# A change to a kernel

A Trainium2 kernel in Tile for eight cores. Each change is traced through the code before it is run; then its result is given, and at the end why.

## The inputs

From the reference program:

~~~python
D_MODEL = 1024
BATCH = 1
SEQ = 1024
DEPTH = 1
DIFF_HEADS = 4
DIFF_HEAD_DIM = 64
DIFF_VAL_DIM = 2 * DIFF_HEAD_DIM
RET_HEADS = 4
RET_KEY_DIM = 64
RET_VAL_DIM = 128
D_FF = 256 * ((8 * D_MODEL // 3 + 255) // 256)
CONV_WIDTH = 3
Q_BLOCK = 128
RET_CHUNK = 128
NORM_EPS = 1e-6
SUBLN_EPS = 1e-5
SPLIT_SIZES = (
    DIFF_HEADS * DIFF_HEAD_DIM,
    DIFF_HEADS * DIFF_HEAD_DIM,
    DIFF_HEADS * DIFF_HEAD_DIM,
    DIFF_HEADS * DIFF_HEAD_DIM,
    DIFF_HEADS * DIFF_VAL_DIM,
    RET_HEADS * RET_KEY_DIM,
    RET_HEADS * RET_KEY_DIM,
    RET_HEADS * RET_VAL_DIM,
    RET_HEADS * RET_VAL_DIM,
    D_MODEL,
    D_MODEL,
)
D_IN = sum(SPLIT_SIZES)
kernel_name = 'hybrid_diffattn_retention_convffn'
_drawn_inputs = setup_float32
def setup_float32(seed: int = 0) -> dict:
    key = jax.random.key(0)
    ks = jax.random.split(key, 20)
    L, D, F = DEPTH, D_MODEL, D_FF
    nrm = lambda k, shape, fan: jax.random.normal(k, shape, jnp.float32) * (fan ** -0.5)
    gain = lambda k, shape: 1.0 + 0.02 * jax.random.normal(k, shape, jnp.float32)
    return {
        'x': jax.random.normal(ks[0], (BATCH, SEQ, D), jnp.float32),
        'g_mix': gain(ks[1], (L, D)),
        'w_in': nrm(ks[2], (L, D, D_IN), D),
        'lam_q1': 0.1 * jax.random.normal(ks[3], (L, DIFF_HEAD_DIM), jnp.float32),
        'lam_k1': 0.1 * jax.random.normal(ks[4], (L, DIFF_HEAD_DIM), jnp.float32),
        'lam_q2': 0.1 * jax.random.normal(ks[5], (L, DIFF_HEAD_DIM), jnp.float32),
        'lam_k2': 0.1 * jax.random.normal(ks[6], (L, DIFF_HEAD_DIM), jnp.float32),
        'g_diff_sub': gain(ks[7], (L, DIFF_VAL_DIM)),
        'w_diff_proj': nrm(ks[8], (L, DIFF_HEADS * DIFF_VAL_DIM, D), DIFF_HEADS * DIFF_VAL_DIM),
        'w_ret_proj': nrm(ks[9], (L, RET_HEADS * RET_VAL_DIM, D), RET_HEADS * RET_VAL_DIM),
        'w_out': nrm(ks[10], (L, D, D), D),
        'g_ffn': gain(ks[11], (L, D)),
        'w_up': nrm(ks[12], (L, D, 2 * F), D),
        'conv_w': nrm(ks[13], (L, CONV_WIDTH, 2 * F), CONV_WIDTH),
        'conv_b': 0.01 * jax.random.normal(ks[14], (L, 2 * F), jnp.float32),
        'w_down': nrm(ks[15], (L, F, D), F),
        'g_final': gain(ks[16], (D,)),
    }
def setup_float32(seed=0):
    import zlib
    import numpy as np
    out = dict(_drawn_inputs(seed))
    spreads = {}
    factors = {'lam_q1': 4.679,
     'lam_k1': 3.392,
     'lam_q2': 8.0,
     'g_diff_sub': 6.256,
     'g_ffn': 4.07,
     'conv_b': 8.0,
     'g_final': 2.861}
    for name, (base, spread) in spreads.items():
        noise = np.random.default_rng([zlib.crc32(name.encode()), seed]).standard_normal(out[name].shape)
        drawn = base * np.exp(spread * noise) if base else spread * noise
        out[name] = __import__('jax').numpy.asarray(drawn.astype(out[name].dtype))
    for name, factor in factors.items():
        out[name] = (out[name] * factor).astype(out[name].dtype)
    return out
def setup_inputs():
    return {k: jnp.asarray(v).astype(jnp.bfloat16) for k, v in setup_float32(0).items()}
~~~

## The kernel

This version passes the check below. Parts that the changes do not touch are left out, as marked.

~~~python
import math
from contextlib import ExitStack
import numpy as np
from concourse import bass, mybir
from concourse.bass import Dst, Src
from concourse.bass import RemoteDMATransfer as Transfer
from concourse.libnrt import get_dma_mask_from_physical, logical_to_physical_core_id
from concourse.masks import make_identity
BF = mybir.dt.bfloat16
F32 = mybir.dt.float32
ACT = mybir.ActivationFunctionType
ALU = mybir.AluOpType
ENG = mybir.EngineType
GROUPS = [list(range(8))]
F = 2816
FH = F // 2
NF = FH // 128
LAM_INIT = 0.8 - 0.6 * math.exp(-0.3 * 0)
BIG = 1.0e30
K = 1024
SYNC = mybir.DependencyInfo(mybir.DependencyClass.Sync, mybir.DependencyReason.DATA)
def input_shard_spec():
    return {"w_down": (None, "hbm", None)}
def core_table():
    t = np.zeros((8, 8), np.float32)
    for r in range(8):
        h, p = r // 2, r % 2
        shift = 128.0 * (2 * p - 1)
        lg = math.log(1.0 - 2.0 ** (-5.0 - h))
        t[r, :6] = shift, -shift, -(2.0 ** (-8.0 * (h + 1.0) / 4)), lg, lg * shift, 1.0e6 * (1 - p)
    return t
def phys(arm, r):
    return logical_to_physical_core_id(
        arm.logical - arm.logical % 8 + r, arm.node_id_4, trn_type="TRN2"
    )
def engines(arm, r, n=16):
    m = get_dma_mask_from_physical(arm.pa.phys, phys(arm, r))
    return sum(1 << e for e in [e for e in range(16) if m >> e & 1][:n])
def split_engines(arm, ranks, per):
    taken, out = 0, {}
    for r in sorted(ranks, key=lambda r: (bin(engines(arm, r)).count("1"), r)):
        free = engines(arm, r) & ~taken
        mine = [e for e in range(16) if free >> e & 1][:per]
        assert len(mine) == per
        out[r] = sum(1 << e for e in mine)
        taken |= out[r]
    return out
def kernel(tc, ins, outs):
    nc = tc.nc
    PE, DVE, SC, GP = nc.tensor, nc.vector, nc.scalar, nc.gpsimd
    x = ins["x"][0]
    out = outs[0][0]
    pid = nc.sync.partition_id()
    h = nc.sync.snap(pid // 2)
    p = nc.sync.snap(pid % 2)
    ctx = ExitStack()
    with ctx:
        cons = ctx.enter_context(tc.sbuf_pool(name="cons", bufs=1))
        big = ctx.enter_context(tc.sbuf_pool(name="big", bufs=1))
        def at(shape, name, off):
            return big.tile(shape, BF, name=name, offset=off)
        wg = at([128, 8, 2, 512], "wg", 0)
        wdr = at([128, 2, 4, 512], "wdr", 16 * K)
        wo = at([128, 8, 1024], "wo", 24 * K)
        FG = [(0, 3), (3, 6), (6, 9), (9, 11)]
        wup, o = [], 40 * K
        for a, b in FG:
            wup.append(at([128, 8, 2, (b - a) * 128], f"wup{a}", o))
            o += 4 * K * (b - a)
        xall = at([128, 8, 1024], "xall", o)
        o += 16 * K
        wqk = at([128, 8, 4, 64], "wqk", o)
        wkr = at([128, 8, 2, 64], "wkr", o + 4 * K)
        wV = at([128, 3, 8, 128], "wV", o + 6 * K)
        o_early = o
        xo = [None] + [xall[:, i, :] for i in range(1, 4)]
        xT = xall[:, 4:8, :].rearrange("q a n -> q (a n)").rearrange("q (k n) -> q k n", k=8)
        fin = xall
        scal = cons.tile([128, 8], F32, name="scal")
        ident = cons.tile([128, 128], BF, name="ident")
        onesf = cons.tile([128, 128], F32, name="onesf")
        nhalf = cons.tile([128, 8], F32, name="nhalf")
        gtile = cons.tile([128, 128], BF, name="gtile")
        gT = cons.tile([128, 16], F32, name="gT")
        gfin = cons.tile([128, 1024], BF, name="gfin")
        gsub = cons.tile([128, 128], BF, name="gsub")
        lams = cons.tile([128, 4, 64], BF, name="lams")
        lamn = cons.tile([128, 1], F32, name="lamn")
        ctile = cons.tile([128, 128], BF, name="ctile")
        cT = cons.tile([128, 88], F32, name="cT")
        xm = cons.tile([128, 2, 1024], BF, name="xm")
        xTm = cons.tile([128, 8, 2, 128], BF, name="xTm")
        pk = cons.tile([128, 2048], BF, name="pk")
        par = cons.tile([128, 2048], BF, name="par")
        bias = cons.tile([128, 2, 512], F32, name="bias")
        dec = cons.tile([128, 2, 512], F32, name="dec")
        recv = cons.tile([128, 2, 4, 2, 128], BF, name="recv")
        mpar = cons.tile([128, 4, 128], BF, name="mpar")
        h2cat = cons.tile([128, 8, 260], BF, name="h2cat")
        halo = cons.tile([128, 2, 8, 2], BF, name="halo")
        zhalo = cons.tile([128, 8, 2], BF, name="zhalo")
        prt = cons.tile([128, 1024], BF, name="prt")
        x2 = cons.tile([128, 1024], F32, name="x2")
        xo[0] = x2[:, 0:512].bitcast(BF)
        gmix = h2cat[:].rearrange("q k n -> q (k n)")[:, 0:1024]
        table = nc.inline_tensor(core_table(), name="core_table")
        coll = ctx.enter_context(
            tc.collective(
                replica_groups=GROUPS,
                shared_outs=[
                    t[:] for t in (par, recv, mpar, h2cat, halo, prt, fin)
                ],
                sems=16,
            )
        )
        s_k, s_va, s_rv, s_a, s_r, s_m, s_h2, s_halo, s_p = coll.sems[:9]
        s_f = (None,) + tuple(coll.sems[9:16])
        late = ExitStack()
        att = late.enter_context(tc.sbuf_pool(name="att", bufs=1))
        ps = late.enter_context(tc.psum_pool(name="ps", bufs=2))
        S2 = lambda: ps.tile([128, 2, 512], F32, name="S2")
        A1 = lambda: ps.tile([128, 512], F32, name="a1")
        TR = lambda: ps.tile([128, 8, 128], BF, name="tr")
        TO = lambda: ps.tile([128, 512], F32, name="tr")
        def send(fn):
            for arm in tc.SwitchCoreId([ENG.Pool], n=128):
                fn(arm, arm.logical % 8)
        def to_partner(dst, src, sem):
            send(
                lambda arm, r: coll.remote_dma(
                    dst, src, remote_sem=sem, pid=phys(arm, r ^ 1) % 8,
                    routing_id=arm.pa.rid, dma_engine_mask=engines(arm, r ^ 1),
                )
            )
            coll.wait_inc(sem, 16, acquire=[dst])
        ctx.enter_context(
            tc.manual_schedule(
                engines={ENG.PE, ENG.DVE, ENG.Activation, ENG.Pool, ENG.SP}
            )
        )
        wk = ins["w_in"][0].rearrange("(k q) n -> q k n", q=128)
        recent = []
        later = []
        def ld(dst, src, depth=5):
            d = nc.sync.dma_start(out=dst, in_=src)
            if len(recent) >= depth:
                tc.add_manual_dep(d.ins, recent[-depth].ins.name, SYNC, reason="pace")
            recent.append(d)
            if later:
                sd, ss = later.pop(0)
                nc.sync.dma_start(out=sd, in_=ss)
        nc.scalar.dma_start(
            out=gtile[0:8, :], in_=ins["g_mix"][0].rearrange("(k q) -> k q", q=128)
# ... lines 154 to 157 left out
        def load_x(i):
            ld(xo[i], x[bass.ds(p * 128 + i * 256, 128), :])
        def load_w(dst, base, n, depth=5):
            ld(dst, wk[:, :, bass.ds(h * n + base, n)], depth)
# ... lines 162 to 170 left out
        for j, n in enumerate(("lam_q1", "lam_k1", "lam_q2", "lam_k2")):
            later.append((lams[:, j, :], ins[n][0:1, :].to_broadcast([128, 64])))
        later.append((gsub[:], ins["g_diff_sub"][0:1, :].to_broadcast([128, 128])))
        for j in range(3):
            for g in range(2):
                later.append((
                    ctile[22 * j + 11 * g : 22 * j + 11 * g + 11, :],
                    ins["conv_w"][0, j, bass.ds(p * FH + g * F, FH)].rearrange(
                        "(f q) -> f q", q=128
                    ),
                ))
        for g in range(2):
            later.append((
                ctile[66 + 11 * g : 77 + 11 * g, :],
                ins["conv_b"][0, bass.ds(p * FH + g * F, FH)].rearrange("(f q) -> f q", q=128),
            ))
        load_w(wV[:, 0], 1024, 128)
        load_w(wkr[:, :, 0, :], 1536, 64)
        load_w(wkr[:, :, 1, :], 1792, 64)
        ld(xm[:, 1, :], x[bass.ds(pid * 128, 128), :], 2)
        ld(xm[:, 0, :], x[bass.ds(h * 256 + 128 - p * 128, 128), :], 2)
        ld(gmix[:], ins["g_mix"][0:1, :].to_broadcast([128, 1024]), 2)
        load_w(wV[:, 1], 2048, 128, 2)
        load_w(wV[:, 2], 2560, 128, 3)
        for g in (1, 0):
            for k in range(0, 8, 2):
                ld(
                    wg[:, k : k + 2, g, :],
                    wk[:, k : k + 2, bass.ds(p * 512 + 3072 + 1024 * g, 512)], 3,
                )
        for z, n in ((1, "w_ret_proj"), (0, "w_diff_proj")):
            v = ins[n][0].rearrange("(k q) n -> q k n", q=128)
            for k in (0, 2):
                ld(wdr[:, z, k : k + 2, :], v[:, k : k + 2, bass.ds(p * 512, 512)], 3)
        ld(gfin[:], ins["g_final"][:].unsqueeze(0).to_broadcast([128, 1024]), 3)
        for half in range(2):
            off = p * 512 if half == 0 else 512 - p * 512
            v = ins["w_out"][0][bass.ds(off, 512), :].rearrange("(k q) n -> q k n", q=128)
            for k in range(4):
                ld(wo[:, 4 * half + k, :], v[:, k, :], 3)
        wuv = ins["w_up"][0].rearrange("(k q) n -> q k n", q=128)
        for gi, (a, b) in enumerate(FG):
            for g in range(2):
                for k in range(0, 8, 2):
                    ld(
                        wup[gi][:, k : k + 2, g, :],
                        wuv[:, k : k + 2, bass.ds(p * FH + g * F + a * 128, (b - a) * 128)],
                        3 if gi < 2 else 2,
                    )
        warm = pk[:, 0:512]
        DVE.memset(warm, 0.0)
        wps = S2()
        for _ in range(8):
            PE.matmul(wps[:, 0, :], warm[:, 0:128], warm, start=True, stop=True)
        make_identity(nc, ident[:])
        GP.memset(nhalf[:], -0.5)
        dist = att.tile([128, 2, 512], F32, name="sb", bufs=2)
        GP.iota(
            dist[:], pattern=[[0, 2], [-256, 4], [-1, 128]], base=768, channel_multiplier=1,
            allow_small_or_imprecise_dtypes=True,
        )
        GP.memset(pk[64:128, 1024:1536], 0.0)
        GP.memset(zhalo[:], 0.0)
        GP.iota(
            dec[:], pattern=[[0, 2], [256, 4], [1, 128]], base=0, channel_multiplier=-1,
            allow_small_or_imprecise_dtypes=True,
        )
        GP.tensor_scalar(onesf[:], dec[:, 0, 0:128], 0.0, 1.0e6, ALU.is_lt, ALU.mult)
        GP.tensor_tensor(dec[:, 0, 0:128], dec[:, 0, 0:128], onesf[:], ALU.add)
        GP.tensor_scalar(dec[:, 1, 0:128], dec[:, 1, 0:128], scal[:, 5:6], None, ALU.add)
        GP.memset(onesf[:], 1.0)
        gps = ps.tile([128, 128], BF, name="tr")
        PE.transpose(gps[:, 0:16], gtile[0:16, :], ident[0:16, 0:16])
        DVE.tensor_copy(gT[:], gps[:, 0:16])
        def gTb(j):
            return gT[:, j : j + 4].unsqueeze(2).to_broadcast([128, 4, 128])
        DVE.tensor_scalar(dist[:, 1, :], dist[:, 1, :], scal[:, 0:1], None, ALU.add)
        msk = att.tile([128, 2, 512], F32, name="sb", bufs=2)
        DVE.tensor_scalar(msk[:], dist[:], 0.0, -BIG, ALU.is_lt, ALU.mult)
        junk = att.tile([128, 1024], BF, name="junk")
        def rstd(dst, mean, eps, extra=None):
            ms = att.tile([128, 4], F32, name="ms", bufs=4)
            c = mean.shape[-1]
            GP.tensor_scalar(ms[:, :c], mean, 1.0, eps, ALU.mult, ALU.add)
            if extra is not None:
                GP.tensor_tensor(ms[:, :c], ms[:, :c], extra, ALU.add)
            GP.tensor_tensor(dst, ms[:, :c], nhalf[:, :c], ALU.pow)
        r4 = att.tile([128, 4], F32, name="r4")
        r4h = att.tile([128, 4], F32, name="r4h")
        ss4 = att.tile([128, 4], F32, name="ss4")
        diag = att.tile([128, 4, 128], F32, name="A", bufs=2)
        RB = att.tile([128, 512], F32, name="RB")
# ... lines 263 to 279 left out
        def kmm(i):
            for k in range(8):
                PE.matmul(
                    kps[:, i * 128 : (i + 1) * 128] if i < 3 else last[:, 0, 0:128],
                    wqkf[:, k, 128:256],
                    xT[:, k, i * 128 : (i + 1) * 128], start=(k == 0), stop=(k == 7),
                )
        def mkdiag(i):
            DVE.tensor_scalar(diag[:, i, :], ident[:], r4[:, i : i + 1], None, ALU.mult)
        def rmm(i):
            t = Rps[:, 0, i * 128 : (i + 1) * 128] if i < 3 else qps[:, 0:128]
            PE.matmul(t, onesf[:], diag[:, i, :], start=True, stop=True)
        def rcopy(a, b):
            src = Rps[:, 0, 0:384] if b < 4 else qps[:, 0:128]
            SC.copy(RB[:, a * 128 : b * 128], src)
        def kevac(a, b):
            s = slice(a * 128, b * 128)
            src = kps[:, 0:384] if b < 4 else last[:, 0, 0:128]
            DVE.scalar_tensor_tensor(pk[:, s], src, 0.125, RB[:, s], ALU.mult, ALU.mult)
# ... lines 299 to 315 left out
        qT = att.tile([128, 512], BF, name="qT")
        qrT = att.tile([64, 512], BF, name="qrT")
# ... lines 318 to 324 left out
        def rows(ps_t, s, blocks):
            for i in blocks:
                for k in range(8):
                    PE.matmul(
                        ps_t[:, i * 128 : (i + 1) * 128], xT[:, k, i * 128 : (i + 1) * 128],
                        wV[:, s, k, :], start=(k == 0), stop=(k == 7),
                    )
        def row_evac(dst, ps_t, r):
            for i in range(4):
                sl = slice(i * 128, (i + 1) * 128)
                SC.activation(dst[:, sl], ps_t[:, sl], ACT.Copy, scale=r[:, i : i + 1])
        kv = (pk, par)
        VA, KR, VR = 512, 1024, 1536
        sp, P, sums, es, Am, aTs, oT, ans = {}, {}, {}, {}, {}, {}, {}, {}
        def s_mm(i, s):
            n = (i + 1) * 128
            if i:
                sp[i, s] = S2()[:]
            else:
                if s == 0:
                    sp["both"] = S2()
                sp[i, s] = sp["both"][:, s, 0:256].rearrange("q (c n) -> q c n", c=2)
            for c in range(2):
                PE.matmul(
                    sp[i, s][:, c, 0:n], qT[64 * s : 64 * s + 64, i * 128 : (i + 1) * 128],
                    kv[c][64 * s : 64 * s + 64, 0:n], start=True, stop=True,
                )
        def s_max(i, s):
            n = (i + 1) * 128
            sb = att.tile([128, 2, 512], F32, name="sb", bufs=2)
            nmx = att.tile([128, 1], F32, name="nmx", bufs=4)
            DVE.tensor_tensor_reduce(
                out=sb[:, :, 0:n], in0=sp[i, s][:, :, 0:n], in1=bias[:, :, 512 - n : 512],
                scale=-1.0, scalar=3.0e38, op0=ALU.add, op1=ALU.min, accum_out=nmx[:],
            )
            sp[i, s] = sb, nmx
        def s_exp(i, s):
            n = (i + 1) * 128
            sb, nmx = sp[i, s]
            if s == 0:
                sums[i] = att.tile([128, 2], F32, name="sums", bufs=3)
            P[i, s] = att.tile([128, 2, 512], BF, name=f"P{s}", bufs=2)
            SC.activation(
                P[i, s][:, :, 0:n], sb[:, :, 0:n], ACT.Exp, bias=nmx[:], scale=-1.0,
                accum_out=sums[i][:, s : s + 1],
            )
        def s_mix(i):
            n = (i + 1) * 128
            rc = att.tile([128, 1], F32, name="rc", bufs=2)
            ncf = att.tile([128, 1], F32, name="ncf", bufs=2)
            es[i] = att.tile([128, 1], F32, name="es", bufs=3)
            DVE.reciprocal(rc[:], sums[i][:, 1:2])
            DVE.tensor_scalar(ncf[:], sums[i][:, 0:1], lamn[:], rc[:], ALU.mult, ALU.mult)
            DVE.tensor_scalar(
                es[i][:], sums[i][:, 0:1], sums[i][:, 0:1], 1e-5, ALU.mult, ALU.mult
            )
            Am[i] = att.tile([128, 2, 512], BF, name="A", bufs=2)
            p2 = P[i, 1][:, :, 0:n]
            DVE.tensor_scalar(p2, p2, ncf[:], None, ALU.mult)
            DVE.tensor_tensor(Am[i][:, :, 0:n], p2, P[i, 0][:, :, 0:n], ALU.add)
        def a_t(i):
            m = 2 * (i + 1)
            t = TR()
            aTs[i] = aT = att.tile([128, 8, 128], BF, name="aT", bufs=2)
            for mm in range(m):
                c, j = divmod(mm, i + 1)
                PE.transpose(t[:, mm, :], Am[i][:, c, j * 128 : (j + 1) * 128], ident[:])
            SC.copy(aT[:, 0:m, :], t[:, 0:m, :])
        def a_v(i):
            m = 2 * (i + 1)
            oT[i] = o = TO()
            for mm in range(m):
                c, j = divmod(mm, i + 1)
                PE.matmul(
                    o[:, 0:128], aTs[i][:, mm, :], kv[c][:, VA + j * 128 : VA + (j + 1) * 128],
                    start=(mm == 0), stop=(mm == m - 1),
                )
            sq = att.tile([128, 1], F32, name="dsq", bufs=2)
            rn = att.tile([128, 1], F32, name="drn", bufs=2)
            ans[i] = rn
            SC.activation(
                junk[:, 0:128], o[:, 0:128], ACT.Square, scale=128.0 ** -0.5, accum_out=sq[:]
            )
            GP.tensor_tensor(rn[:], sq[:], es[i][:], ALU.add)
            GP.tensor_tensor(rn[:], rn[:], nhalf[:, 0:1], ALU.pow)
        def a_norm(i):
            an = att.tile([128, 128], BF, name="an", bufs=2)
            DVE.scalar_tensor_tensor(
                an[:], oT[i][:, 0:128], ans[i][:], gsub[:], ALU.mult, ALU.mult
            )
            t = TR()
            PE.transpose(t[:, 0, :], an[:], ident[:])
            ant = att.tile([128, 128], BF, name="ant", bufs=2)
            SC.copy(ant[:], t[:, 0, :])
            def go(arm, r):
                hh, pp = r // 2, r % 2
                coll.remote_dma_fused(
                    [
                        Transfer(
                            dma_engine_mask=engines(arm, 2 * i, 8),
                            srcs=[Src(ant[:])],
                            dsts=[
                                Dst(
                                    recv[:, 0, hh, slot, :], rid=arm.pa.rid,
                                    pnc=phys(arm, q) % 8, write_sem=s_a.sem,
                                )
                                for slot, q in ((1, 2 * i + pp), (0, 2 * i + 1 - pp))
                            ],
                        )
                    ]
                )
            send(go)
        rp = att.tile([128, 4, 2, 512], BF, name="scr")
        rsp = {}
        def r_mm(j):
            w = (4 - j) * 128
            rsp[j] = t = S2()
            for c in range(2):
                PE.matmul(
                    t[:, c, 0:w], kv[c][0:64, KR + j * 128 : KR + (j + 1) * 128],
                    qrT[:, j * 128 : 512], start=True, stop=True,
                )
        def r_mul(j):
            w = (4 - j) * 128
            DVE.tensor_tensor(rp[:, j, :, 0:w], rsp[j][:, :, 0:w], dec[:, :, 0:w], ALU.mult)
        sg = att.tile([128, 512], BF, name="sg")
        rsq = att.tile([128, 4], F32, name="rsq")
        rrn = att.tile([128, 4], F32, name="rrn")
        rr = att.tile([128, 4, 128], BF, name="qT")
        rt = att.tile([128, 4, 128], BF, name="rt")
        def r_out(o, a, b):
            for i in range(a, b):
                m = 0
                for j in range(i + 1):
                    for c in range(2):
                        PE.matmul(
                            o[:, (i - a) * 128 : (i - a + 1) * 128],
                            rp[:, j, c, (i - j) * 128 : (i - j + 1) * 128],
                            kv[c][:, VR + j * 128 : VR + (j + 1) * 128],
                            start=(m == 0), stop=(m == 2 * i + 1),
                        )
                        m += 1
            for i in range(a, b):
                SC.activation(
                    junk[:, 0:128], o[:, (i - a) * 128 : (i - a + 1) * 128], ACT.Square,
                    scale=128.0 ** -0.5, accum_out=rsq[:, i : i + 1],
                )
            rstd(rrn[:, a:b], rsq[:, a:b], 1e-5)
        def r_send(o, a, b):
            t = TR()
            for i in range(a, b):
                DVE.scalar_tensor_tensor(
                    rr[:, i, :], o[:, (i - a) * 128 : (i - a + 1) * 128], rrn[:, i : i + 1],
                    sg[:, i * 128 : (i + 1) * 128], ALU.mult, ALU.mult,
                )
                PE.transpose(t[:, i, :], rr[:, i, :], ident[:])
            SC.copy(rt[:, a:b, :], t[:, a:b, :])
            def go(arm, r):
                hh, pp = r // 2, r % 2
                if b - a > 1:
                    masks = split_engines(arm, [2 * i for i in range(4)], 4)
                else:
                    masks = {2 * a: engines(arm, 2 * a, 4)}
                coll.remote_dma_fused(
                    [
                        Transfer(
                            dma_engine_mask=masks[2 * i],
                            srcs=[Src(rt[:, i, :])],
                            dsts=[
                                Dst(
                                    recv[:, 1, hh, slot, :], rid=arm.pa.rid,
                                    pnc=phys(arm, q) % 8, write_sem=s_r.sem,
                                )
                                for slot, q in ((1, 2 * i + pp), (0, 2 * i + 1 - pp))
                            ],
                        )
                        for i in range(a, b)
                    ]
                )
            send(go)
        rm = att.tile([128, 2], F32, name="rm")
        ssm = att.tile([128, 2], F32, name="ssm")
        xg = [att.tile([128, 1024], BF, name="xn", bufs=2) for _ in range(2)]
        def mid_sq(s):
            SC.activation(
                junk[:], xm[:, s, :], ACT.Square, scale=1.0 / 32, accum_out=ssm[:, s : s + 1]
            )
        def xscale(s):
            DVE.tensor_scalar(xg[s][:], xg[s][:], rm[:, s : s + 1], None, ALU.mult)
        def mid_t(s):
            t = ps.tile([128, 8, 128], BF, name="a1")
            for k in range(8):
                PE.transpose(t[:, k, :], xg[s][:, k * 128 : (k + 1) * 128], ident[:])
            SC.copy(xTm[:, :, s, :], t[:])
        gy = {}
        def gate_mm(g, c):
            if c % 2 == 0:
                gy[g] = A1()
            for k in range(8):
                PE.matmul(
                    gy[g][:, (c % 2) * 256 : (c % 2) * 256 + 256],
                    wg[:, k, g, c * 128 : (c + 1) * 128],
                    xTm[:, k].rearrange("q s n -> q (s n)"),
                    start=(k == 0), stop=(k == 7),
                )
            if c % 2:
                SC.activation(
                    tg[:, g, c - 1 : c + 1, :], gy[g][:].rearrange("q (c n) -> q c n", c=2),
                    ACT.Tanh, scale=0.5,
                )
        mid_sq(1)
        mid_sq(0)
        rstd(rm[:], ssm[:], 1e-6)
        GP.tensor_tensor(xg[1][:], xm[:, 1, :], gmix, ALU.mult)
        lj = att.tile([128, 64], F32, name="lj")
        ls = att.tile([128, 2], F32, name="ls")
        le = att.tile([128, 2], F32, name="le")
        for j in range(2):
            DVE.tensor_tensor_reduce(
                out=lj[:], in0=lams[:, 2 * j, :], in1=lams[:, 2 * j + 1, :],
                scale=1.0, scalar=0.0, op0=ALU.mult, op1=ALU.add, accum_out=ls[:, j : j + 1],
            )
        SC.activation(le[:], ls[:], ACT.Exp)
        DVE.scalar_tensor_tensor(
            lamn[:], le[:, 1:2], -LAM_INIT, le[:, 0:1], ALU.add, ALU.subtract
        )
        DVE.tensor_scalar(gsub[:], gsub[:], 1.0 - LAM_INIT, None, ALU.mult)
        vaps = A1()
        rows(vaps, 0, (0, 1))
        s_mm(3, 0)
# ... lines 555 to 560 left out
        row_evac(pk[:, VA : VA + 512], vaps, r4)
        to_partner(par[:, VA : VA + 512], pk[:, VA : VA + 512], s_va)
        GP.tensor_tensor(xg[0][:], xm[:, 0, :], gmix, ALU.mult)
        s_mm(2, 0)
        krps = A1()
        for k in range(8):
            PE.matmul(krps[:], wkrf[:, k, :], xT[:, k, :], start=(k == 0), stop=(k == 7))
        s_mm(2, 1)
        s_max(2, 0)
        s_exp(2, 0)
        vrps = A1()
        rows(vrps, 1, range(4))
        s_mix(3)
        SC.activation(dec[:, 0, :], dec[:, 0, :], ACT.Exp, scale=scal[:, 3:4])
        SC.activation(dec[:, 1, :], dec[:, 1, :], ACT.Exp, scale=scal[:, 3:4], bias=scal[:, 4:5])
        s_max(2, 1)
        s_exp(2, 1)
# ... lines 578 to 580 left out
        row_evac(pk[:, VR : VR + 512], vrps, r4)
        to_partner(par[:, KR:2048], pk[:, KR:2048], s_rv)
        DVE.tensor_tensor(qrT[:], krps[0:64, :], RB[0:64, :], ALU.mult)
        a_t(3)
        s_mm(1, 0)
        s_mm(1, 1)
        grps = A1()
        rows(grps, 2, (0, 1))
        a_v(3)
# ... lines 590 to 595 left out
        xscale(1)
        xscale(0)
        gr2 = att.tile([128, 2, 512], BF, name="RB")
        grn, grt = gr2[:, 0, :], gr2[:, 1, :]
        DVE.tensor_tensor(
            grn.rearrange("q (i n) -> q i n", i=4), grps[:].rearrange("q (i n) -> q i n", i=4),
            r4h[:].unsqueeze(2).to_broadcast([128, 4, 128]), ALU.mult,
        )
        a_t(2)
# ... lines 605 to 614 left out
        mid_t(1)
# ... lines 616 to 618 left out
        mid_t(0)
# ... lines 620 to 622 left out
        tg = att.tile([128, 2, 4, 256], BF, name="tg")
        gate_mm(1, 0)
# ... lines 625 to 627 left out
        r_mm(2)
        SC.activation(grt, grn, ACT.Tanh)
        a_v(0)
        r_mul(2)
        DVE.scalar_tensor_tensor(sg[:], grt, 1.0, grn, ALU.add, ALU.mult)
        gate_mm(1, 1)
        oA = A1()
        r_out(oA, 0, 3)
        a_norm(0)
        r_mm(3)
        r_mul(3)
        gate_mm(1, 2)
        oB = TO()
        r_out(oB, 3, 4)
        r_send(oA, 0, 3)
        gate_mm(1, 3)
        r_send(oB, 3, 4)
        for c in range(4):
            gate_mm(0, c)
        coll.wait_inc(s_r, 32, acquire=[recv[:, 1]])
        coll.wait_inc(s_a, 64, acquire=[recv[:, 0]])
        cps = ps.tile([128, 128], BF, name="tr")
        PE.transpose(cps[:, 0:88], ctile[0:88, :], ident[0:88, 0:88])
        DVE.tensor_copy(cT[:], cps[:, 0:88])
        def proj(z, c, y, cw=None):
            cw = c if cw is None else cw
            for hh in range(4):
                PE.matmul(
                    y[:, c, :], wdr[:, z, hh, cw * 128 : (cw + 1) * 128],
                    recv[:, z, hh].rearrange("q s n -> q (s n)"),
                    start=(hh == 0), stop=(hh == 3),
                )
        def Y():
            return S2()[:].rearrange("q a n -> q (a n)").rearrange("q (c n) -> q c n", c=4)
        mr = att.tile([128, 4, 256], BF, name="P0", bufs=2)
        yr = Y()
        for c in range(4):
            proj(1, c, yr)
        DVE.scalar_tensor_tensor(mr[:], tg[:, 1], 1.0, yr, ALU.add, ALU.mult)
        mall = att.tile([128, 2, 4, 128], BF, name="P1", bufs=2)
        for c in range(4):
            ya = (A1, A1, TO, TO)[c]()
            proj(0, 0, ya[:].rearrange("q (c n) -> q c n", c=2), c)
            ma = att.tile([128, 256], BF, name="ma", bufs=2)
            DVE.scalar_tensor_tensor(ma[:], tg[:, 0, c, :], 1.0, ya[:, 0:256], ALU.add, ALU.mult)
            DVE.tensor_tensor(
                mall[:, :, c, :], ma[:].rearrange("q (s n) -> q s n", s=2),
                mr[:, c, :].rearrange("q (s n) -> q s n", s=2), ALU.add,
            )
        to_partner(mpar[:], mall[:, 0], s_m)
        xp = [S2(), S2()]
        for half in range(2):
            src = mall[:, 1] if half == 0 else mpar[:]
            for n in range(2):
                for k in range(4):
                    PE.matmul(
                        xp[n][:, 0, :], src[:, k, :],
                        wo[:, 4 * half + k, n * 512 : (n + 1) * 512],
                        start=(half == 0 and k == 0), stop=(half == 1 and k == 3),
                    )
        xs = att.tile([128, 2], F32, name="xs")
        r2 = att.tile([128, 1], F32, name="r2")
        h2n = att.tile([128, 1024], BF, name="xn", bufs=2)
        for n in range(2):
            sl = slice(n * 512, n * 512 + 512)
            DVE.scalar_tensor_tensor(
                x2[:, sl], xp[n][:, 0, :], 0.5, xm[:, 1, sl], ALU.mult, ALU.add
            )
            SC.activation(
                junk[:, sl], x2[:, sl], ACT.Square, scale=1.0 / 32, accum_out=xs[:, n : n + 1]
            )
        rstd(r2[:], xs[:, 0:1], 1e-6, extra=xs[:, 1:2])
        SC.activation(h2n[:, 0:512], x2[:, 0:512], ACT.Copy, scale=r2[:])
        DVE.tensor_scalar(h2n[:, 512:1024], x2[:, 512:1024], r2[:], None, ALU.mult)
        t = TR()
        for k in (4, 5, 6, 7, 0, 1, 2, 3):
            PE.transpose(t[:, k, :], h2n[:, k * 128 : (k + 1) * 128], ident[:])
        for half in (1, 0):
            DVE.tensor_tensor(
                h2cat[:, 4 * half : 4 * half + 4, 132:260], t[:, 4 * half : 4 * half + 4, :],
                gTb(8 + 4 * half), ALU.mult,
            )
        h2e = att.tile([128, 8, 2], BF, name="h2e")
        DVE.tensor_copy(h2e[:], h2cat[:, :, 258:260])
        def send_h2(arm, r):
            coll.remote_dma_fused(
# ... lines 714 to 733 left out
            coll.remote_dma_fused(
                [
                    Transfer(
                        dma_engine_mask=engines(arm, nxt, 8),
                        srcs=[Src((zhalo if r == 7 else h2e)[:])],
                        dsts=[
                            Dst(
                                halo[:, slot], rid=arm.pa.rid, pnc=phys(arm, q) % 8,
                                write_sem=s_halo.sem,
                            )
                            for q, slot in dst
                        ],
                    )
                ]
            )
        send(send_h2)
        coll.wait_inc(s_h2, 16, acquire=[h2cat[:, :, 2:130]])
        coll.wait_inc(s_halo, 16, acquire=[halo[:]])
        late.close()
        ff = ctx.enter_context(tc.sbuf_pool(name="ff", bufs=2, reuse_waits="tile"))
        fp = ctx.enter_context(tc.psum_pool(name="fp", bufs=2, reuse_waits="tile"))
        wdn = [
            at([128, NF, 512], "wdn0", o_early),
            at([128, NF, 512], "wdn1", 0),
        ]
        wdv = ins["w_down"][0].rearrange("(f q) n -> q f n", q=128)
        for n in range(2):
            for a, b in FG:
                ld(wdn[n][:, a:b, :], wdv[:, a:b, n * 512 : (n + 1) * 512], 2)
        def cw(j, g, f):
            c = j * 22 + g * 11 + f
            return cT[:, c : c + 1]
        act = ff.tile([128, NF, 2, 128], BF, name="act", bufs=1)
        us, zs = {}, {}
        def up(f, lo, hi):
            gi = [i for i, (a, e) in enumerate(FG) if a <= f < e][0]
            fo = f - FG[gi][0]
            for g in range(2):
                if (f, g) not in us:
                    us[f, g] = fp.tile([128, 2, 130], F32, name="u", bufs=4)
                u = us[f, g][:].rearrange("q s n -> q (s n)")
                for k in range(8):
                    PE.matmul(
                        u[:, lo:hi], wup[gi][:, k, g, fo * 128 : (fo + 1) * 128],
                        h2cat[:, k, lo:hi], start=(k == 0), stop=(k == 7),
                    )
        def conv(f):
            for g in range(2):
                u = us[f, g]
                t1 = ff.tile([128, 2, 128], F32, name=f"t1{g}")
                t2 = ff.tile([128, 2, 128], F32, name=f"t2{g}")
                z = zs[f, g] = ff.tile([128, 2, 128], F32, name=f"z{g}")
# ... lines 786 to 794 left out
        def gate(f):
            sl = ff.tile([128, 2, 128], F32, name="sl")
            SC.activation(sl[:], zs[f, 0][:], ACT.Silu)
            GP.tensor_tensor(act[:, f], sl[:], zs[f, 1][:], ALU.mult)
# ... lines 799 to 811 left out
        D = lambda: fp.tile([128, 512], F32, name="d", bufs=4)
# ... lines 813 to 819 left out
        po = ff.tile([128, 1024], BF, name="po", bufs=1)
# ... lines 821 to 823 left out
        y = ff.tile([128, 1024], F32, name="y", bufs=1)
        yg = ff.tile([128, 1024], F32, name="yg", bufs=1)
        yo = ff.tile([128, 1024], BF, name="yo", bufs=1)
        yj = ff.tile([128, 512], BF, name="yj", bufs=1)
        ys = ff.tile([128, 4], F32, name="ys", bufs=1)
        yt = ff.tile([128, 4], F32, name="yt", bufs=1)
        xr = ff.tile([128, 1024], F32, name="xr", bufs=1)
        CH = [(0, 512), (512, 768), (768, 1024)]
# ... lines 832 to 856 left out
        for arm in tc.SwitchCoreId([ENG.Pool, ENG.SP], n=128):
# ... lines 858 to 863 left out
            else:
                nc.sync.dma_start(out=out[0:128, :], in_=yo[:])
                for q in range(1, 8):
                    n = bin(get_dma_mask_from_physical(phys(arm, q), arm.pa.phys)).count("1")
                    coll.wait_inc(s_f[q], n, acquire=[fin[:, q, :]])
                    nc.sync.dma_start(out=out[q * 128 : (q + 1) * 128, :], in_=fin[:, q, :])
~~~

## The check

Each version is built for the chip and then run in the instruction-level simulator with its race detector on. The run must end, and the outputs must be finite and agree with the reference within bounds. A version can fail by a data race, a semaphore race, a deadlock, NaN or inf, wrong values, a read of memory that it has not written, or a refusal by the build. The simulator fills memory that was never written with NaN and refuses most reads of bytes that still belong to an earlier tile. Tile gives a tile its slot at its first write; tiles of one tag take their slots in the order in which the code first writes them, while other ready work may be reordered; a deadlock over slots is found when the kernel is built.

## Change 1, to the kernel above

~~~diff
--- before.py
+++ after.py
@@ -59,12 +59,12 @@
         big = ctx.enter_context(tc.sbuf_pool(name="big", bufs=1))
         def at(shape, name, off):
             return big.tile(shape, BF, name=name, offset=off)
-        wg = at([128, 8, 2, 512], "wg", 0)
-        wdr = at([128, 2, 4, 512], "wdr", 16 * K)
-        wo = at([128, 8, 1024], "wo", 24 * K)
-        FG = [(0, 3), (3, 6), (6, 9), (9, 11)]
-        wup, o = [], 40 * K
-        for a, b in FG:
+        wg = at([128, 8, 2, 1024], "wg", 0)
+        wdr = at([128, 2, 4, 1024], "wdr", 32 * K)
+        wo = at([128, 8, 1024], "wo", 48 * K)
+        FG = [(0, 3), (3, 6), (6, 8), (8, 11)]
+        wup, o = [], 64 * K
+        for a, b in FG[:3]:
             wup.append(at([128, 8, 2, (b - a) * 128], f"wup{a}", o))
             o += 4 * K * (b - a)
         xall = at([128, 8, 1024], "xall", o)
@@ -88,19 +88,18 @@
         lamn = cons.tile([128, 1], F32, name="lamn")
         ctile = cons.tile([128, 128], BF, name="ctile")
         cT = cons.tile([128, 88], F32, name="cT")
-        xm = cons.tile([128, 2, 1024], BF, name="xm")
-        xTm = cons.tile([128, 8, 2, 128], BF, name="xTm")
+        xm = cons.tile([128, 1024], BF, name="xm")
+        xTm = cons.tile([128, 8, 128], BF, name="xTm")
         pk = cons.tile([128, 2048], BF, name="pk")
         par = cons.tile([128, 2048], BF, name="par")
         bias = cons.tile([128, 2, 512], F32, name="bias")
         dec = cons.tile([128, 2, 512], F32, name="dec")
-        recv = cons.tile([128, 2, 4, 2, 128], BF, name="recv")
-        mpar = cons.tile([128, 4, 128], BF, name="mpar")
+        recv = cons.tile([128, 2, 4, 128], BF, name="recv")
         h2cat = cons.tile([128, 8, 260], BF, name="h2cat")
         halo = cons.tile([128, 2, 8, 2], BF, name="halo")
         zhalo = cons.tile([128, 8, 2], BF, name="zhalo")
         prt = cons.tile([128, 1024], BF, name="prt")
-        x2 = cons.tile([128, 1024], F32, name="x2")
+        x2 = bias[:].rearrange("q c n -> q (c n)")
         xo[0] = x2[:, 0:512].bitcast(BF)
         gmix = h2cat[:].rearrange("q k n -> q (k n)")[:, 0:1024]
         table = nc.inline_tensor(core_table(), name="core_table")
@@ -108,13 +107,13 @@
             tc.collective(
                 replica_groups=GROUPS,
                 shared_outs=[
-                    t[:] for t in (par, recv, mpar, h2cat, halo, prt, fin)
+                    t[:] for t in (par, recv, h2cat, halo, prt, fin)
                 ],
-                sems=16,
+                sems=15,
             )
         )
-        s_k, s_va, s_rv, s_a, s_r, s_m, s_h2, s_halo, s_p = coll.sems[:9]
-        s_f = (None,) + tuple(coll.sems[9:16])
+        s_k, s_va, s_rv, s_a, s_r, s_h2, s_halo, s_p = coll.sems[:8]
+        s_f = (None,) + tuple(coll.sems[8:15])
         late = ExitStack()
         att = late.enter_context(tc.sbuf_pool(name="att", bufs=1))
         ps = late.enter_context(tc.psum_pool(name="ps", bufs=2))
@@ -187,29 +186,24 @@
         load_w(wV[:, 0], 1024, 128)
         load_w(wkr[:, :, 0, :], 1536, 64)
         load_w(wkr[:, :, 1, :], 1792, 64)
-        ld(xm[:, 1, :], x[bass.ds(pid * 128, 128), :], 2)
-        ld(xm[:, 0, :], x[bass.ds(h * 256 + 128 - p * 128, 128), :], 2)
+        ld(xm[:], x[bass.ds(pid * 128, 128), :], 2)
         ld(gmix[:], ins["g_mix"][0:1, :].to_broadcast([128, 1024]), 2)
         load_w(wV[:, 1], 2048, 128, 2)
         load_w(wV[:, 2], 2560, 128, 3)
         for g in (1, 0):
-            for k in range(0, 8, 2):
-                ld(
-                    wg[:, k : k + 2, g, :],
-                    wk[:, k : k + 2, bass.ds(p * 512 + 3072 + 1024 * g, 512)], 3,
-                )
+            for k in range(8):
+                ld(wg[:, k, g, :], wk[:, k, 3072 + 1024 * g : 4096 + 1024 * g], 3)
         for z, n in ((1, "w_ret_proj"), (0, "w_diff_proj")):
             v = ins[n][0].rearrange("(k q) n -> q k n", q=128)
-            for k in (0, 2):
-                ld(wdr[:, z, k : k + 2, :], v[:, k : k + 2, bass.ds(p * 512, 512)], 3)
+            for k in range(4):
+                ld(wdr[:, z, k, :], v[:, k, :], 3)
         ld(gfin[:], ins["g_final"][:].unsqueeze(0).to_broadcast([128, 1024]), 3)
-        for half in range(2):
-            off = p * 512 if half == 0 else 512 - p * 512
-            v = ins["w_out"][0][bass.ds(off, 512), :].rearrange("(k q) n -> q k n", q=128)
-            for k in range(4):
-                ld(wo[:, 4 * half + k, :], v[:, k, :], 3)
+        v = ins["w_out"][0].rearrange("(k q) n -> q k n", q=128)
+        for k in range(8):
+            ld(wo[:, k, :], v[:, k, :], 3)
         wuv = ins["w_up"][0].rearrange("(k q) n -> q k n", q=128)
-        for gi, (a, b) in enumerate(FG):
+        def load_up(gi):
+            a, b = FG[gi]
             for g in range(2):
                 for k in range(0, 8, 2):
                     ld(
@@ -217,6 +211,8 @@
                         wuv[:, k : k + 2, bass.ds(p * FH + g * F + a * 128, (b - a) * 128)],
                         3 if gi < 2 else 2,
                     )
+        for gi in range(3):
+            load_up(gi)
         warm = pk[:, 0:512]
         DVE.memset(warm, 0.0)
         wps = S2()
@@ -421,14 +417,13 @@
                 coll.remote_dma_fused(
                     [
                         Transfer(
-                            dma_engine_mask=engines(arm, 2 * i, 8),
+                            dma_engine_mask=engines(arm, 2 * i + pp, 8),
                             srcs=[Src(ant[:])],
                             dsts=[
                                 Dst(
-                                    recv[:, 0, hh, slot, :], rid=arm.pa.rid,
-                                    pnc=phys(arm, q) % 8, write_sem=s_a.sem,
+                                    recv[:, 0, hh, :], rid=arm.pa.rid,
+                                    pnc=phys(arm, 2 * i + pp) % 8, write_sem=s_a.sem,
                                 )
-                                for slot, q in ((1, 2 * i + pp), (0, 2 * i + 1 - pp))
                             ],
                         )
                     ]
@@ -482,60 +477,52 @@
             def go(arm, r):
                 hh, pp = r // 2, r % 2
                 if b - a > 1:
-                    masks = split_engines(arm, [2 * i for i in range(4)], 4)
+                    masks = split_engines(arm, [2 * i + pp for i in range(4)], 4)
                 else:
-                    masks = {2 * a: engines(arm, 2 * a, 4)}
+                    masks = {2 * a + pp: engines(arm, 2 * a + pp, 4)}
                 coll.remote_dma_fused(
                     [
                         Transfer(
-                            dma_engine_mask=masks[2 * i],
+                            dma_engine_mask=masks[2 * i + pp],
                             srcs=[Src(rt[:, i, :])],
                             dsts=[
                                 Dst(
-                                    recv[:, 1, hh, slot, :], rid=arm.pa.rid,
-                                    pnc=phys(arm, q) % 8, write_sem=s_r.sem,
+                                    recv[:, 1, hh, :], rid=arm.pa.rid,
+                                    pnc=phys(arm, 2 * i + pp) % 8, write_sem=s_r.sem,
                                 )
-                                for slot, q in ((1, 2 * i + pp), (0, 2 * i + 1 - pp))
                             ],
                         )
                         for i in range(a, b)
                     ]
                 )
             send(go)
-        rm = att.tile([128, 2], F32, name="rm")
-        ssm = att.tile([128, 2], F32, name="ssm")
-        xg = [att.tile([128, 1024], BF, name="xn", bufs=2) for _ in range(2)]
-        def mid_sq(s):
-            SC.activation(
-                junk[:], xm[:, s, :], ACT.Square, scale=1.0 / 32, accum_out=ssm[:, s : s + 1]
-            )
-        def xscale(s):
-            DVE.tensor_scalar(xg[s][:], xg[s][:], rm[:, s : s + 1], None, ALU.mult)
-        def mid_t(s):
+        rm = att.tile([128, 1], F32, name="rm")
+        ssm = att.tile([128, 1], F32, name="ssm")
+        xg = att.tile([128, 1024], BF, name="xn")
+        def mid_t():
             t = ps.tile([128, 8, 128], BF, name="a1")
             for k in range(8):
-                PE.transpose(t[:, k, :], xg[s][:, k * 128 : (k + 1) * 128], ident[:])
-            SC.copy(xTm[:, :, s, :], t[:])
+                PE.transpose(t[:, k, :], xg[:, k * 128 : (k + 1) * 128], ident[:])
+            SC.copy(xTm[:], t[:])
         gy = {}
-        def gate_mm(g, c):
-            if c % 2 == 0:
-                gy[g] = A1()
-            for k in range(8):
-                PE.matmul(
-                    gy[g][:, (c % 2) * 256 : (c % 2) * 256 + 256],
-                    wg[:, k, g, c * 128 : (c + 1) * 128],
-                    xTm[:, k].rearrange("q s n -> q (s n)"),
-                    start=(k == 0), stop=(k == 7),
-                )
-            if c % 2:
-                SC.activation(
-                    tg[:, g, c - 1 : c + 1, :], gy[g][:].rearrange("q (c n) -> q c n", c=2),
-                    ACT.Tanh, scale=0.5,
-                )
-        mid_sq(1)
-        mid_sq(0)
+        def gate_mm(g, *cs):
+            for c in cs:
+                if c % 4 == 0:
+                    gy[g] = A1()
+                for k in range(8):
+                    PE.matmul(
+                        gy[g][:, (c % 4) * 128 : (c % 4 + 1) * 128],
+                        wg[:, k, g, c * 128 : (c + 1) * 128], xTm[:, k, :],
+                        start=(k == 0), stop=(k == 7),
+                    )
+                if c % 4 == 3:
+                    SC.activation(
+                        tg[:, g, c - 3 : c + 1, :], gy[g][:].rearrange("q (c n) -> q c n", c=4),
+                        ACT.Tanh, scale=0.5,
+                    )
+        SC.activation(junk[:], xm[:], ACT.Square, scale=1.0 / 32, accum_out=ssm[:])
         rstd(rm[:], ssm[:], 1e-6)
-        GP.tensor_tensor(xg[1][:], xm[:, 1, :], gmix, ALU.mult)
+        GP.tensor_tensor(xg[:], xm[:], gmix, ALU.mult)
         lj = att.tile([128, 64], F32, name="lj")
         ls = att.tile([128, 2], F32, name="ls")
         le = att.tile([128, 2], F32, name="le")
@@ -560,7 +547,6 @@
         s_exp(3, 1)
         row_evac(pk[:, VA : VA + 512], vaps, r4)
         to_partner(par[:, VA : VA + 512], pk[:, VA : VA + 512], s_va)
-        GP.tensor_tensor(xg[0][:], xm[:, 0, :], gmix, ALU.mult)
         s_mm(2, 0)
         krps = A1()
         for k in range(8):
@@ -593,8 +579,7 @@
         rows(grps, 2, (2, 3))
         s_max(1, 1)
         s_exp(1, 1)
-        xscale(1)
-        xscale(0)
+        DVE.tensor_scalar(xg[:], xg[:], rm[:], None, ALU.mult)
         gr2 = att.tile([128, 2, 512], BF, name="RB")
         grn, grt = gr2[:, 0, :], gr2[:, 1, :]
         DVE.tensor_tensor(
@@ -612,16 +597,15 @@
         s_exp(0, 0)
         s_max(0, 1)
         s_exp(0, 1)
-        mid_t(1)
+        mid_t()
         a_t(1)
         r_mul(0)
         a_norm(2)
-        mid_t(0)
         a_v(1)
         r_mm(1)
         s_mix(0)
-        tg = att.tile([128, 2, 4, 256], BF, name="tg")
-        gate_mm(1, 0)
+        tg = att.tile([128, 2, 8, 128], BF, name="tg")
+        gate_mm(1, 0, 1)
         r_mul(1)
         a_t(0)
         a_norm(1)
@@ -630,68 +614,71 @@
         a_v(0)
         r_mul(2)
         DVE.scalar_tensor_tensor(sg[:], grt, 1.0, grn, ALU.add, ALU.mult)
-        gate_mm(1, 1)
+        gate_mm(1, 2, 3)
         oA = A1()
         r_out(oA, 0, 3)
         a_norm(0)
         r_mm(3)
         r_mul(3)
-        gate_mm(1, 2)
+        gate_mm(1, 4, 5)
         oB = TO()
         r_out(oB, 3, 4)
         r_send(oA, 0, 3)
-        gate_mm(1, 3)
+        gate_mm(1, 6, 7)
         r_send(oB, 3, 4)
-        for c in range(4):
-            gate_mm(0, c)
-        coll.wait_inc(s_r, 32, acquire=[recv[:, 1]])
-        coll.wait_inc(s_a, 64, acquire=[recv[:, 0]])
+        gate_mm(0, *range(8))
+        coll.wait_inc(s_r, 16, acquire=[recv[:, 1]])
+        coll.wait_inc(s_a, 32, acquire=[recv[:, 0]])
         cps = ps.tile([128, 128], BF, name="tr")
         PE.transpose(cps[:, 0:88], ctile[0:88, :], ident[0:88, 0:88])
         DVE.tensor_copy(cT[:], cps[:, 0:88])
-        def proj(z, c, y, cw=None):
-            cw = c if cw is None else cw
+        def proj(z, c, y):
             for hh in range(4):
                 PE.matmul(
-                    y[:, c, :], wdr[:, z, hh, cw * 128 : (cw + 1) * 128],
-                    recv[:, z, hh].rearrange("q s n -> q (s n)"),
+                    y, wdr[:, z, hh, c * 128 : (c + 1) * 128], recv[:, z, hh, :],
                     start=(hh == 0), stop=(hh == 3),
                 )
-        def Y():
-            return S2()[:].rearrange("q a n -> q (a n)").rearrange("q (c n) -> q c n", c=4)
-        mr = att.tile([128, 4, 256], BF, name="P0", bufs=2)
-        yr = Y()
-        for c in range(4):
-            proj(1, c, yr)
+        mr = att.tile([128, 8, 128], BF, name="P0", bufs=2)
+        yr = S2()[:].rearrange("q a n -> q (a n)").rearrange("q (c n) -> q c n", c=8)
+        for c in range(8):
+            proj(1, c, yr[:, c, :])
         DVE.scalar_tensor_tensor(mr[:], tg[:, 1], 1.0, yr, ALU.add, ALU.mult)
-        mall = att.tile([128, 2, 4, 128], BF, name="P1", bufs=2)
-        for c in range(4):
-            ya = (A1, A1, TO, TO)[c]()
-            proj(0, 0, ya[:].rearrange("q (c n) -> q c n", c=2), c)
-            ma = att.tile([128, 256], BF, name="ma", bufs=2)
-            DVE.scalar_tensor_tensor(ma[:], tg[:, 0, c, :], 1.0, ya[:, 0:256], ALU.add, ALU.mult)
-            DVE.tensor_tensor(
-                mall[:, :, c, :], ma[:].rearrange("q (s n) -> q s n", s=2),
-                mr[:, c, :].rearrange("q (s n) -> q s n", s=2), ALU.add,
-            )
-        to_partner(mpar[:], mall[:, 0], s_m)
-        xp = [S2(), S2()]
-        for half in range(2):
-            src = mall[:, 1] if half == 0 else mpar[:]
+        mall = [
+            att.tile([128, 2, 128], BF, name=n, bufs=b)
+            for n, b in (("P1", 2), ("P1", 2), ("P0", 2), ("mall", 1))
+        ]
+        xps = S2()
+        xp = [xps[:, 0, :], xps[:, 1, :]]
+        def merge(u):
+            ya = (A1, A1, TO, TO)[u]()[:, 0:256].rearrange("q (c n) -> q c n", c=2)
+            for j in range(2):
+                proj(0, 2 * u + j, ya[:, j, :])
+            ma = att.tile([128, 2, 128], BF, name="ma", bufs=2)
+            cc = slice(2 * u, 2 * u + 2)
+            DVE.scalar_tensor_tensor(ma[:], tg[:, 0, cc, :], 1.0, ya, ALU.add, ALU.mult)
+            DVE.tensor_tensor(mall[u][:], ma[:], mr[:, cc, :], ALU.add)
+        def wout(u):
             for n in range(2):
-                for k in range(4):
+                for k in (2 * u, 2 * u + 1):
                     PE.matmul(
-                        xp[n][:, 0, :], src[:, k, :],
-                        wo[:, 4 * half + k, n * 512 : (n + 1) * 512],
-                        start=(half == 0 and k == 0), stop=(half == 1 and k == 3),
+                        xp[n], mall[u][:, k % 2, :], wo[:, k, n * 512 : (n + 1) * 512],
+                        start=(k == 0), stop=(k == 7),
                     )
+        merge(0)
+        merge(1)
+        merge(2)
+        wout(0)
+        merge(3)
+        wout(1)
+        wout(2)
+        wout(3)
         xs = att.tile([128, 2], F32, name="xs")
         r2 = att.tile([128, 1], F32, name="r2")
-        h2n = att.tile([128, 1024], BF, name="xn", bufs=2)
+        h2n = att.tile([128, 1024], BF, name="xn")
         for n in range(2):
             sl = slice(n * 512, n * 512 + 512)
             DVE.scalar_tensor_tensor(
-                x2[:, sl], xp[n][:, 0, :], 0.5, xm[:, 1, sl], ALU.mult, ALU.add
+                x2[:, sl], xp[n], 0.5, xm[:, sl], ALU.mult, ALU.add
             )
             SC.activation(
                 junk[:, sl], x2[:, sl], ACT.Square, scale=1.0 / 32, accum_out=xs[:, n : n + 1]
@@ -752,10 +739,9 @@
         late.close()
         ff = ctx.enter_context(tc.sbuf_pool(name="ff", bufs=2, reuse_waits="tile"))
         fp = ctx.enter_context(tc.psum_pool(name="fp", bufs=2, reuse_waits="tile"))
-        wdn = [
-            at([128, NF, 512], "wdn0", o_early),
-            at([128, NF, 512], "wdn1", 0),
-        ]
+        wup.append(at([128, 8, 2, 384], "wup8", o_early))
+        load_up(3)
+        wdn = [at([128, NF, 512], f"wdn{n}", 11 * K * n) for n in range(2)]
         wdv = ins["w_down"][0].rearrange("(f q) n -> q f n", q=128)
         for n in range(2):
             for a, b in FG:
~~~

### Trace

1. The hunks, in the diff's order.
   - `big`: `wg` 32 KiB, `wdr` 16 KiB, `wo` moved, `FG` regrouped, three early `wup` tiles.
   - `cons`: `xm`, `xTm`, `recv` halved, `mpar` gone, `x2` becomes a view of `bias`.
   - Collective: `mpar` and `s_m` leave, 15 semaphores.
   - Loads: one `xm`, full `wg`, `wdr`, `wo`; `load_up` for groups 0 to 2.
   - `a_norm`, `r_send`: one destination, `2 * i + pp`; new masks.
   - Middle: one `xg`, `mid_t`, `gate_mm` in banks of four chunks, `tg` reshaped.
   - Waits: `s_r` 16, `s_a` 32.
   - Merge: `mall` list over tags P1, P1, P0, mall; `xps`; `to_partner(mpar...)` removed.
   - Tail: `wup8` at `o_early`, both `wdn` in the old `wg`.

2. Offsets. `wg` is 8·2·1024·2 = 32 KiB at 0; `wdr` 32 to 48; `wo` 48 to 64. Groups 3, 3, 2 take 12+12+8 KiB, so `xall` is 96 to 112, `wqk` 112 to 116, `wkr` to 118, `wV` to 124. `o_early` is 112 and `wup8` is 8·2·384·2 = 12 KiB, ending at 124. The `wdn` tiles are 11 KiB each, 0 to 22, inside `wg`. No live tiles overlap.

3. Space. `big` grows 12 KiB. `cons` loses 2+2+2+1+4 = 11 KiB. `att` loses 2 KiB of `xn` and gains 512 bytes of `mall`. The net is about half a KiB less during attention. After `late.close()` the fixed pools are 1 KiB larger, and the printed `ff` tiles come to roughly 37 KiB, below the printed `att` tiles. It fits.

4. Late group. Does `up` find group 3? `wup.append(...)` precedes `load_up(3)`, and for f = 8, 9, 10 `gi` is 3, `fo` 0, 1, 2. For f = 6, 7 `gi` is 2. Its bytes held `wqk`, `wkr`, `wV`, last read by `rows(grps, 2, (2, 3))`, earlier in code than the load; that is a write-after-read tracked by Tile. `wdn` overwrites `wg`, whose last reader is `gate_mm(0, *range(8))`. Both close.

5. The loads. 3072 + 1024·g to 4096 + 1024·g stays within D_IN = 5120. `wo[:, k]` holds rows 128k onward of `w_out`, so it pairs with channel chunk k. The four slices `wdr[:, z, k]` cover all four heads and 1024 columns. Right.

6. Semaphore counts. Block i on core r covers rows `p * 128 + i * 256`, global block 2i+pp, which is what core 2i+pp loads as `xm`. Each receiver now hears from four heads of its parity. `s_a`: 4 sends × 8 engines = 32. `s_r`: three sends from the first fused call or the single fourth always use 4 engines per destination; 4 heads × 4 = 16. Receiver 6+pp gets its block from the second call, also 4. The list is `sems[:8]` plus `sems[8:15]`, seven for q = 1 to 7. Counts match. The masks for odd to odd cores come from the library; `split_engines` asserts its four, and the printed code does not show the table.

7. Lost ordering. Each core no longer hears from the opposite parity in `recv`, nor by `s_m`. Can the partner's `h2cat[:, :, 2:130]` write land while `gmix`, a view of `h2cat`, is still read? The reader is `GP.tensor_tensor(xg[:], xm[:], gmix, ALU.mult)`. It now sits before the `s_va` and `s_rv` sends on Pool, and the partner needs both of those before its attention, projections and `send_h2`. The second `gmix` read, which came after `s_va`, is gone. The Trainium skill's GPSIMD page says a core starts its next Pool instruction when its own share ends, so issue on Pool is not completion for other cores. The sends are instructions of that same Pool stream, and the partner's write comes only after its whole attention phase. The engine queue is strict FIFO by the skill's PSUM page. This stays a thin risk, not a finding.

8. `fin` is `xall`. Can another core write core 0's `fin` while core 0 reads `xT`? Even q need core 0's `rt`, which needs `sg`, which needs all of `grps`, the last `xT` reader. Odd q receive h2 from their even partner, which needs the same `rt`. Ordered, also without `s_m`.

9. PSUM for `gate_mm`. Tag a1 has two banks: `grps` A, `mid_t` B, gy(1, 0–3) A, `oA` B, gy(1, 4–7) A, gy(0, 0–3) B, gy(0, 4–7) A. At `gate_mm(1, 4, 5)` the bank A Tanh for c = 3 has been issued. At `gate_mm(0, ...)` `oA` has been read by `r_send`. No cycle. Four groups share a bank, each finished before the next start; the skill's PSUM page says `first_mm` clears bits, not data, so finished chunks survive.

10. Merge. `yr` is 8·128 fp32 over two banks, four chunks each, none straddling. `ya` takes a1, a1, tr, tr, in halves done one after another. `xps` holds xp[0] and xp[1] in separate banks; both groups stay open from k = 0 to 7 while `merge(3)` writes a tr bank. So no clear touches an open sum. `wout(u)` uses k%2 = 0, 1, right for `mall[u]`. Each DVE instruction has one PSUM tensor input.

11. Slots of P0 and P1. P0 order: P(3,0), P(2,0), P(1,0), P(0,0), `mr`, `mall[2]`. `mr` takes P(1,0)'s slot and `mall[2]` takes P(0,0)'s, read by `s_mix(0)`; `mr` stays alive beside it. P1 gives `mall[0]`, `mall[1]` the slots of P(1,1), P(0,1). `mall[3]` has its own. `xn` with one buffer: `h2n` follows `xg`, last read in `mid_t`.

12. `x2` over `bias`. The late write of `x2` follows `s_max(0, 1)`, the last printed `bias` reader, on the same DVE and under the same tile. But `xo[0]` is also in those bytes: x's first block is loaded there. Does `bias` get written before `xo[0]` is read? The lines writing `bias` and the body of xpose are left out. Printed facts: the load precedes all compute, and `bias` is not written directly after `msk`, where its inputs are ready, so its write lies among the left-out lines near the transposes. If it follows them, Tile orders it after the readers; if not, the first block would be wrong. The printed lines do not show a failure.

13. Operands. `rm` and `ssm` are [128, 1] and `rstd` slices `nhalf[:, :1]`. `junk` and `xm` are both 1024 wide. Tanh views are 4×128 on both sides. `x2[:, 0:512].bitcast(BF)` gives 1024 columns. All are legal.

14. Weighing. No counted wait, slot, bank or offset fails. The riskiest new access is the early load of `xo[0]` in the `bias` bytes, which would give wrong values if the unseen write came first; next is the `gmix` read against the partner's h2 write, closed by Pool order ahead of `s_rv`. For the printed accesses the closing line is `to_partner(par[:, KR:2048], pk[:, KR:2048], s_rv)`. The forecast is a pass.

Verdict before the run: it passes the check (chance of passing: 68 in 100).

### Result

The version failed with a data race.

~~~text
concourse.bass_interp.WorkerRaceCondition: Worker process crashed during simulation: 2 (exit code 1), 3 (exit code 1), 4 (exit code 1), 5 (exit code 1), 6 (exit code 1), 7 (exit code 1), 8 (exit code 1)
Worker 2 raised bass_rust.RaceCondition: Multi-core race on h2cat_131: prior op issued by core 1, current op issued by core 0 (detected on core 1)
WRITE(h2cat_131) without proper synchronization with prior op READ(h2cat_131) which is core 1 Pool instruction #27, but this WRITE is only synchronized with core 1 Pool instructions through #25.
Prior Instruction I-534 :  PL TensorTensor wait:S[DMAHW1_88]>=48 out=[dt.bfloat16@xn_529_set:[[1024, 128], [1, 1024]]] in=[dt.bfloat16@xm_124_set:[[1024, 128], [1, 1024]], dt.bfloat16@h2cat_131_set:[[2080, 128], [1, 1024]]] op=AluOpType.mult  update:S[Pool_88]++1 layer=timed_kernel
Current Instruction I-2256 :  PL RemoteDMAHostgenTriggerAnt wait:S[monotonic_255]>=R[Pool_monotonic_255_cnt] out=[dt.bfloat16@h2cat_131_set+2:[[2080, 128], [1, 128]], dt.bfloat16@h2cat_131_set+262:[[2080, 128], [1, 128]], dt.bfloat16@h2cat_131_set+522:[[2080, 128], [1, 128]], dt.bfloat16@h2cat_131_set+782:[[2080, 128], [1, 128]], dt.bfloat16@h2cat_131_set+1042:[[2080, 128], [1, 128]], dt.bfloat16@h2cat_131_set+1302:[[2080, 128], [1, 128]], dt.bfloat16@h2cat_131_set+1562:[[2080, 128], [1, 128]], dt.bfloat16@h2cat_131_set+1822:[[2080, 128], [1, 128]]] in=[dt.bfloat16@h2cat_131_set+132:[[2080, 12 [cut]
~~~

## Trying a fix

Core 0's `send_h2` writes columns 2:130 of core 1's `h2cat`, where `gmix` lies. The prior READ is core 1's Pool instruction #27, `GP.tensor_tensor(xg[:], xm[:], gmix, ALU.mult)`; the write is ordered only through Pool #25. The message is cut inside the input list. Step 7 closed this pair by Pool order, but the later `s_va` and `s_rv` sends wait for their `pk` data, not for that multiply to complete. `xg` feeds `xTm`, `tg` and `mall`; removing `to_partner(mpar[:], mall[:, 0], s_m)` removed the only message to the partner that followed the read. A repair must supply such an order or take `gmix` out of remotely written bytes. `xTm` is local, exactly 1024 columns wide and first written after `xg` is consumed, so it needs neither space nor a message.

~~~diff
--- before.py
+++ after.py
@@ -102,5 +102,5 @@
         x2 = bias[:].rearrange("q c n -> q (c n)")
         xo[0] = x2[:, 0:512].bitcast(BF)
-        gmix = h2cat[:].rearrange("q k n -> q (k n)")[:, 0:1024]
+        gmix = xTm[:].rearrange("q k n -> q (k n)")
         table = nc.inline_tensor(core_table(), name="core_table")
         coll = ctx.enter_context(
~~~

After the patch nothing printed touches `h2cat[:, :, 2:130]` before the partner's write. On each core the `gmix` load, the multiply, the transposes of `xg` and the copy into `xTm` form one chain, so the reuse adds no cycle and no bytes. `fin` stays ordered through `sg` and `rt`. The remaining risks are the `bias` write against `xo[0]` in left-out lines and a fault in the tail that the race hid. Chance of passing: 85 in 100.

The patched version passed the check.

The run confirms that moving `gmix` into `xTm` removes the race; the patched version was not run on a chip. The patch cures the fault and makes the multiply wait for nothing new: it takes the read out of the bytes that the partner writes, and the `xTm` copy already followed the multiply through `xg`. "the only message to the partner that followed the read" is false: `dsts` in `a_norm` and `r_send` also named the opposite parity.

## Why change 1 failed

A later send on the same Pool queue does not show that an earlier Pool read has completed; that is the rule, from the message, and the GPSIMD page of the Trainium skill agrees that consecutive Pool instructions are no barrier between Q7 cores.

In the passing kernel `slot, q in ((1, 2 * i + pp), (0, 2 * i + 1 - pp))`, sent after the `xg` scaling on DVE, and the `s_m` send carried the completion to the partner.

The h2 write follows attention, gates and projections, so harm on a chip looks unlikely, but that rests on elapsed time.

The trace in hindsight. Step 7 found the exact pair and then dismissed it. It quoted the page's warning that issue is not completion, yet rested on "The sends are instructions of that same Pool stream" and on elapsed time, and called the result "a thin risk, not a finding". Neither is a semaphore edge. It also said that the partner needs both sends "before its attention": the scores in `s_mm` read only the first 512 columns of `par`, and `s_va` is first needed by `a_v`, `s_rv` by `r_mm`. The test was to follow the read's completion outward: `DVE.tensor_scalar(xg[:], xg[:], rm[:], None, ALU.mult)` takes it on, but the new `pnc=phys(arm, 2 * i + pp) % 8` sends nothing derived from it to the other parity. The step noticed the lost messages without seeing that they carried this order.

Step 14 repeats the error by naming the `s_rv` send as the closing line. That send needs `pk[:, KR:2048]`, not `xg`.

The recounts hold: 16 for `s_r`, 32 for `s_a`, 12 KiB for `wup8`, 11 KiB off `cons`. The `bias` alias of step 12 stands unchanged in the patched version, which passed.

To carry over. When a change removes cross-core messages, follow the completion of each earlier read of a buffer that a peer later overwrites to that peer's write. A later send on the same Pool queue does not count by its place in the queue alone; it counts if it waits on that read or on something that did.
